# A change to a kernel

A Trainium2 kernel in Tile. Each change is traced through the code before it is run; then its result is given, and at the end why.

## The inputs

From the reference program:

~~~python
D_MODEL = 2048
BATCH = 1
SEQ = 256
DEPTH = 2
HEAD_DIM = 128
N_HEADS = D_MODEL // HEAD_DIM
N_HEADS_FOX = N_HEADS // 2
N_HEADS_DIL = N_HEADS - N_HEADS_FOX
DILATED_PATTERNS = ((128, 1), (512, 4), (2048, 16))
N_HEADS_NSA = N_HEADS
N_KV_NSA = 4
CMP_BLOCK = 32
CMP_STRIDE = 16
SLC_BLOCK = 64
N_SELECT = 16
WINDOW_NSA = 512
Q_BLOCK = 128
NSA_Q_BLOCK = 32
ROPE_THETA = 500000.0
ROPE_DIM = HEAD_DIM // 4
D_FF = 4 * D_MODEL
EPS = 1e-6
NEG = -1e30
FORCED_SCORE = 1e9
SCALE = HEAD_DIM ** -0.5
N_EVEN = (DEPTH + 1) // 2
N_ODD = DEPTH // 2
FOX_W = N_HEADS_FOX * HEAD_DIM
DIL_W = N_HEADS_DIL * HEAD_DIM
EVEN_IN = 4 * FOX_W + N_HEADS_FOX + 3 * DIL_W
Q_NSA_W = N_HEADS_NSA * HEAD_DIM
KV_NSA_W = N_KV_NSA * HEAD_DIM
ODD_IN = Q_NSA_W + 6 * KV_NSA_W + 3 * N_HEADS_NSA
kernel_name = 'hybrid_fox_dilated_nsa_trunk'
_drawn_inputs = setup_inputs
def setup_inputs(seed: int = 0) -> dict:
    key = jax.random.key(seed)
    keys = iter(jax.random.split(key, 40))
    def nrm(shape, scale):
        return jax.random.normal(next(keys), shape, jnp.float32) * scale
    def gain(shape):
        return 1.0 + 0.02 * jax.random.normal(next(keys), shape, jnp.float32)
    D = D_MODEL
    return {
        'x': nrm((BATCH, SEQ, D), 1.0),
        'ln_mix_g': gain((DEPTH, D)),
        'ln_mlp_g': gain((DEPTH, D)),
        'w_mlp_up': nrm((DEPTH, D, D_FF), D ** -0.5),
        'w_mlp_down': nrm((DEPTH, D_FF, D), D_FF ** -0.5),
        'even_w_in': nrm((N_EVEN, D, EVEN_IN), D ** -0.5),
        'even_b_f': nrm((N_EVEN, N_HEADS_FOX), 0.1),
        'even_w_out': nrm((N_EVEN, FOX_W + DIL_W, D), (FOX_W + DIL_W) ** -0.5),
        'even_g_q_fox': gain((N_EVEN, HEAD_DIM)),
        'even_g_k_fox': gain((N_EVEN, HEAD_DIM)),
        'even_g_q_dil': gain((N_EVEN, HEAD_DIM)),
        'even_g_k_dil': gain((N_EVEN, HEAD_DIM)),
        'odd_w_in': nrm((N_ODD, D, ODD_IN), D ** -0.5),
        'odd_w_out': nrm((N_ODD, Q_NSA_W, D), Q_NSA_W ** -0.5),
        'odd_phi_k_pe': nrm((N_ODD, CMP_BLOCK, HEAD_DIM), 0.1),
        'odd_phi_k_w1': nrm((N_ODD, CMP_BLOCK * HEAD_DIM, HEAD_DIM), (CMP_BLOCK * HEAD_DIM) ** -0.5),
        'odd_phi_k_w2': nrm((N_ODD, HEAD_DIM, HEAD_DIM), HEAD_DIM ** -0.5),
        'odd_phi_v_pe': nrm((N_ODD, CMP_BLOCK, HEAD_DIM), 0.1),
        'odd_phi_v_w1': nrm((N_ODD, CMP_BLOCK * HEAD_DIM, HEAD_DIM), (CMP_BLOCK * HEAD_DIM) ** -0.5),
        'odd_phi_v_w2': nrm((N_ODD, HEAD_DIM, HEAD_DIM), HEAD_DIM ** -0.5),
        'odd_g_q': gain((N_ODD, HEAD_DIM)),
        'odd_g_kc': gain((N_ODD, HEAD_DIM)),
        'odd_g_ks': gain((N_ODD, HEAD_DIM)),
        'odd_g_kw': gain((N_ODD, HEAD_DIM)),
    }
def setup_inputs(seed=0):
    import zlib
    import numpy as np
    out = dict(_drawn_inputs(seed))
    spreads = {}
    factors = {'ln_mix_g': 5.054,
     'even_b_f': 4.992,
     'even_g_q_fox': 8.0,
     'even_g_k_fox': 8.0,
     'even_g_q_dil': 8.0,
     'even_g_k_dil': 8.0,
     'odd_phi_k_pe': 8.0,
     'odd_phi_v_pe': 7.899,
     'odd_g_q': 8.0,
     'odd_g_kc': 8.0,
     'odd_g_ks': 8.0,
     'odd_g_kw': 8.0}
    for name, (base, spread) in spreads.items():
        noise = np.random.default_rng([zlib.crc32(name.encode()), seed]).standard_normal(out[name].shape)
        drawn = base * np.exp(spread * noise) if base else spread * noise
        out[name] = jnp.asarray(drawn.astype(out[name].dtype))
    for name, factor in factors.items():
        out[name] = (out[name] * factor).astype(out[name].dtype)
    return out
~~~

## The kernel

This version passes the check below. Parts that the changes do not touch are left out, as marked.

~~~python
import math
from contextlib import ExitStack
import numpy as np
import concourse.bass as bass
import concourse.tile as tile
from concourse import mybir
from concourse._compat import with_exitstack
F32 = mybir.dt.float32
F32R = mybir.dt.float32r
AF = mybir.ActivationFunctionType
ALU = mybir.AluOpType
AX = mybir.AxisListType
S = 256
D = 2048
DFF = 8192
HD = 128
KT = D // 128
NT = KT // 2
ROOM = 2
NB = D // 512
EPS = 1e-6
NEG = -1e30
SCALE = HD ** -0.5
NCMP = 15
ROPE = 32
FOX_W = 1024
class Layout:
    def __init__(self, items):
        self.at, n = {}, 0
        for name, w in items:
            self.at[name] = (n, w)
            n += w
        self.width = n
    def __call__(self, t, name):
        a, w = self.at[name]
        return t[:, a:a + w]
ROPED = ("qd", "kd", "oq", "oks", "okw", "okc")
VEC = Layout(
# ... lines 39 to 41 left out
ROWS = Layout([("row_" + n, ROPE) for n in ROPED] + [("swp_" + n, ROPE) for n in ROPED])
CON = Layout([("mask", 384), ("lc", 384), ("mc", 2 * NCMP), ("m01", 2 * NCMP)])
ROT = Layout([("cos", 2 * ROPE), ("sin", 2 * ROPE), ("cosc", ROPE), ("sinc", ROPE), ("triu", 256)])
def constants():
    c = {CON: np.zeros((128, CON.width), np.float32), ROT: np.zeros((128, ROT.width), np.float32)}
    def put(name, a):
        for lay in c:
            if name in lay.at:
                at, w = lay.at[name]
                c[lay][:a.shape[0], at:at + w] = a
    inv = (1.0 / (np.float32(500000.0) ** (np.arange(0, ROPE, 2, dtype=np.float32) / np.float32(ROPE)))).astype(np.float32)
    def tables(pos):
        ang = pos.astype(np.float32)[:, None] * inv
        cs, sn = np.cos(ang).astype(np.float32), np.sin(ang).astype(np.float32)
        return np.concatenate([cs, cs], 1), np.concatenate([-sn, sn], 1)
# ... lines 57 to 59 left out
    a, b = tables(np.tile(np.arange(NCMP) * 16 + 31, 4))
# ... lines 61 to 66 left out
    def lc(dist):
        n = ((dist >= 0) & (dist <= 128)).astype(int)
        n += (dist >= 0) & (dist % 4 == 0) & (dist // 4 <= 128)
        n += (dist >= 0) & (dist % 16 == 0) & (dist // 16 <= 128)
        return np.where(n > 0, np.log(np.maximum(n, 1)), NEG).astype(np.float32)
# ... lines 72 to 78 left out
class Task:
    def __init__(self, gen):
        self.gen, self.ready, self.when, self.kind, self.done = gen, 0, None, None, False
class Background:
    APART = {"s": 4, "t": 3, "o": 5, "d": 3}
    def __init__(self):
        self.tasks, self.t, self.last = [], 0, {}
    def spawn(self, gen, delay=2):
        task = Task(gen)
        task.ready = self.t + delay
        self.tasks.append(task)
        return task
    def step(self, task):
        try:
            wait = next(task.gen)
            wait, task.kind = wait if isinstance(wait, tuple) else (wait, None)
            task.ready, task.when = (self.t, wait) if callable(wait) else (self.t + wait, None)
        except StopIteration:
            task.done = True
            self.tasks.remove(task)
    def slot(self, room=1):
        self.t += 1
        for task in sorted(self.tasks, key=lambda x: x.ready):
            k = task.kind
            if (room and task.ready <= self.t and (task.when is None or task.when())
                    and (k is None or self.last.get(k, -99) + self.APART[k] <= self.t)):
                if k:
                    self.last[k] = self.t
                self.step(task)
                room -= 1
    def need(self, *tasks):
        while any(not x.done for x in tasks):
            self.slot()
@with_exitstack
def trunk_kernel(ctx: ExitStack, tc: tile.TileContext, x, w_up, w_down, even_w_in, even_w_out,
                 odd_w_in, odd_w_out, k_w1, k_w2, v_w1, v_w2, vec, rows, con, rot_in, ident_in, out):
    nc = tc.nc
    pool = ctx.enter_context(tc.tile_pool(name="sb", bufs=1))
    psum = ctx.enter_context(tc.tile_pool(name="ps", bufs=1, space=bass.MemoryType.PSUM))
    ctx.enter_context(tc.manual_schedule())
    def sb(name, shape, dt=F32):
        return pool.tile(shape, dt, name=name)
    bank = [psum.tile([128, 512], F32, name=f"bank{i}") for i in range(8)]
# ... lines 122 to 127 left out
    NRAW, NHL = 3, 4
# ... lines 129 to 131 left out
    T = [sb(f"t{i}", [128, 1024]) for i in range(10)]
    SQ = [sb(f"sq{i}", [128, 512]) for i in range(2)]
    NHT = 8
    WARM = 2
    SM = [sb(f"sm{i}", [128, 384]) for i in range(NHT)]
# ... lines 137 to 145 left out
    def load_x(a, b):
        nc.sync.dma_start(xs[:, :, a * 128:b * 128], xv[:, :, a * 128:b * 128])
    def load_tables():
        nc.scalar.dma_start(T[8][:, :ROWS.width], rows)
        nc.scalar.dma_start(T[9][:, :ROT.width], rot_in)
        nc.scalar.dma_start(cons, con)
# ... lines 152 to 159 left out
    def chunk(pieces):
        chunks.append(pieces)
        return len(chunks) - 1
    def weight_chunk(w, k0, nk, segs):
        width = sum(n for _, n in segs)
        pieces, at = [], 0
        for c0, n in segs:
            src = w[k0 * 128:(k0 + nk) * 128, c0:c0 + n].rearrange("(k p) c -> p k c", p=128)
            pieces.append((nk, width, at, n, src))
            at += n
        return chunk(pieces)
    X_WITH = {(0, 0): (0, 2), (0, 1): (2, 4), (1, 0): (4, 8), (2, 0): (8, 12), (2, 1): (12, 16)}
    def load(c):
        r = raw[c % NRAW]
        for k0 in range(2 if c <= 2 else 1):
            if (c, k0) in X_WITH:
                load_x(*X_WITH[c, k0])
            for nk, width, at, n, src in chunks[c]:
                dst = r[:, :nk * width].rearrange("p (k c) -> p k c", k=nk)[:, :, at:at + n]
                ks = slice(k0, k0 + 1) if c <= 2 else slice(0, nk)
                nc.sync.dma_start(dst[:, ks], src[:, ks])
    def split(u):
        c, off, cols, gen, _ = units[u]
        r = raw[c % NRAW][:, off:off + cols]
        h, lo = wh[u % NHL][:, :cols], wl[u % NHL][:, :cols]
        for i in (range(0, cols, 512) if u == 0 else (None,)):
            at = slice(i, i + 512) if u == 0 else slice(0, cols)
            nc.scalar.activation(h[:, at], r[:, at], AF.Copy)
            if u:
                yield
            nc.vector.tensor_tensor(lo[:, at], r[:, at], h[:, at], ALU.subtract)
        left[c] -= 1
    left = []
    def run():
# ... lines 194 to 197 left out
        def loads():
            nonlocal loaded
            while loaded < len(chunks) and (loaded < NRAW or left[loaded - NRAW] == 0):
                load(loaded)
                loaded += 1
        def ahead(u):
            return split(u) if u < len(units) and units[u][4] else iter(())
        loads()
        first = norms[0].tasks[0]
        for u in range(NHL - 1):
            if not first.done:
                bg.step(first)
            for _ in ahead(u):
                pass
            loads()
        load_tables()
        for u, (c, _, _, gen, is_split) in enumerate(units):
            rest = ahead(u + NHL - 1)
            next(rest, None)
            for _ in gen(u):
                bg.slot(2 if u < NT else ROOM)
                next(rest, None)
            for _ in rest:
                pass
            if not is_split:
                left[c] -= 1
            loads()
    def a_units(w, segs, lhs, kts, evac, banks, pre=None, nk=4):
# ... lines 226 to 228 left out
        for i0 in range(0, len(kts), nk):
            group = kts[i0:i0 + nk]
            assert group == list(range(group[0], group[0] + nk))
            ci = weight_chunk(w, group[0], nk, segs)
            step = per if ci else 1
            for j0 in range(0, nk, step):
                ks = group[j0:j0 + step]
                def gen(u, ks=ks, per=step, first=(i0 + j0 == 0), last=(i0 + j0 + step >= len(kts))):
# ... lines 237 to 243 left out
                    if first or last:
                        for hf in range(2):
                            o = bks[hf]
                            for n, k in enumerate(ks):
                                st = first and n == 0
                                nc.tensor.matmul(o, lhs(k, 0, hf), h[:, n], start=st, stop=False)
                                nc.tensor.matmul(o, lhs(k, 0, hf), lo[:, n], start=False, stop=False)
                                nc.tensor.matmul(o, lhs(k, 1, hf), h[:, n], start=False,
                                                 stop=last and n == len(ks) - 1)
                                if n < len(ks) - 1:
                                    yield
                            if last:
                                evac(hf, o)
                            yield
                    else:
                        for n, k in enumerate(ks):
                            for i, (part, w_) in enumerate(((0, h), (0, lo), (1, h))):
                                for hf in range(2):
                                    nc.tensor.matmul(bks[hf], lhs(k, part, hf), w_[:, n], start=False, stop=False)
                                    if 2 * i + hf in (2, 5):
                                        yield
                units.append((ci, j0 * width, step * width, gen, True))
    def wide_units(w, segs, lhs, evac, banks, pre):
        for i0 in range(0, KT, 2):
            ci = weight_chunk(w, i0, 2, segs)
            for k in (i0, i0 + 1):
                def gen(u, k=k):
                    pre([k])
                    h, lo = wh[u % NHL], wl[u % NHL]
                    for cb in range(2):
                        at = slice(cb * 512, cb * 512 + 512)
                        for hf in range(2):
                            o = banks[2 * cb + hf]
                            nc.tensor.matmul(o, lhs(k, 0, hf), h[:, at], start=k == 0, stop=False)
                            nc.tensor.matmul(o, lhs(k, 0, hf), lo[:, at], start=False, stop=False)
                            nc.tensor.matmul(o, lhs(k, 1, hf), h[:, at], start=False, stop=k == KT - 1)
                            if k == KT - 1:
                                evac(cb, hf, o)
                            yield
                units.append((ci, (k - i0) * 1024, 1024, gen, True))
    def t_units(w, c0, m, rhs, evac, pre):
        ci = weight_chunk(w, 0, KT, [(c0, m)])
        def gen(u):
# ... lines 287 to 290 left out
            for k in range(KT):
                nc.tensor.matmul(o, h[:, k], rhs(k), start=k == 0, stop=False)
                nc.tensor.matmul(o[:, :S], lo[:, k], rhs(k)[:, :S], start=False, stop=k == KT - 1)
                if k % 4 == 3 and k < KT - 1:
                    yield
            a, b = T[8][:m, 0:S], T[8][:m, S:2 * S]
            nc.scalar.activation(a, o[:, S:], AF.Copy)
            nc.vector.tensor_tensor(b, o[:, :S], a, ALU.add)
            def turn():
                t = rotate("tp", bank[3:5])
                for hf in range(2):
                    nc.tensor.transpose(t[:, hf * m:(hf + 1) * m], b[:, hf * 128:(hf + 1) * 128], ident[:m, :m])
                for hf in range(2):
                    evac(hf, t[:, hf * m:(hf + 1) * m])
                yield 2
# ... lines 306 to 308 left out
    turned = []
    def blocks(dst, src):
        nc.vector.transpose(dst.rearrange("p (q j i) -> p q j i", q=4, j=4), src.rearrange("p (j q i) -> p q j i", j=4, q=4))
    def across(dst, src, a):
        for q in range(4):
            nc.sync.dma_start(dst[32 * q:32 * q + 32].rearrange("i (s a c) -> i s a c", a=4, c=128)[:, :, a],
                              src[32 * a:32 * a + 32].rearrange("i (s q c) -> i s q c", q=4, c=128)[:, :, q])
    class Norm:
        def __init__(self, name, gain):
            self.gain = gain
            self.ss = sb("ss_" + name, [128, 2, NB])
            self.r = sb("r_" + name, [128, 6])
            self.r2 = sb("r2_" + name, [128, 2])
            self.tasks = {}
            self.rtask = None
        def square(self, n, hf):
            nc.scalar.activation(SQ[hf], xs[:, hf, n * 512:(n + 1) * 512], AF.Square,
                                 accum_out=self.ss[:, hf, n:n + 1])
        def stats(self):
            r = self.r
            nc.vector.tensor_reduce(r[:, 2:4], self.ss, AX.X, ALU.add)
            nc.vector.tensor_scalar(r[:, 2:4], r[:, 2:4], 1.0 / D, EPS, op0=ALU.mult, op1=ALU.add)
            nc.gpsimd.tensor_tensor(r[:, 0:2], r[:, 2:4], nhalf[:, 0:2], ALU.pow)
            nc.vector.tensor_scalar(r[:, 2:4], r[:, 0:2], HD ** -0.5, None, op0=ALU.mult)
            nc.vector.tensor_scalar(r[:, 4:6], r[:, 0:2], -1.0, None, op0=ALU.mult)
            nc.vector.tensor_tensor(self.r2, r[:, 0:2], r[:, 0:2], ALU.mult)
        def transpose(self, n, banks):
            for m in range(2):
                b = banks[m]
                for i in range(2):
                    for hf in range(2):
                        k = 4 * n + 2 * m + i
                        nc.tensor.transpose(b[:, i * S + hf * 128:i * S + hf * 128 + 128],
                                            xs[:, hf, k * 128:(k + 1) * 128], ident)
                for i in range(2):
                    k = 4 * n + 2 * m + i
                    g = self.gain[:, k:k + 1]
                    nc.scalar.activation(xT[:, k, 0], b[:, i * S:(i + 1) * S], AF.Copy, scale=g)
                    nc.vector.scalar_tensor_tensor(xT[:, k, 1], b[:, i * S:(i + 1) * S], g, xT[:, k, 0],
                                                   op0=ALU.mult, op1=ALU.subtract)
                yield 2
        def rows(self):
            if not self.rtask.done:
                bg.need(self.rtask)
            return self.r
        def start(self, n, banks, delay):
            self.tasks[n] = bg.spawn(self.transpose(n, banks), delay)
# ... lines 356 to 365 left out
                if j < 4:
                    x_, g, h, lo = self.tile_parts(d, n, j)
                    nc.scalar.activation(h, x_, AF.Copy, scale=g)
                if j:
                    x_, g, h, lo = self.tile_parts(d, n, j - 1)
                    nc.vector.scalar_tensor_tensor(lo, x_, g, h, op0=ALU.mult, op1=ALU.subtract)
                yield 1
        def tile_parts(self, d, n, j):
            k = 4 * n + j
            return (d.rearrange("p (s j t) -> p j s t", s=8, j=4)[:, j], self.gain[:, k:k + 1],
                    *(xT[:, k, part].rearrange("p (s t) -> p s t", s=8) for part in range(2)))
        def put(self, n, turned_, banks):
            if n < turned_:
                self.tasks[n] = bg.spawn(self.turn(n), 2)
            else:
                self.start(n, banks, 4)
        def need(self, ks):
            for n in {k // 4 for k in ks}:
                bg.need(self.tasks[n])
    norms = [Norm("a0", v_("gmix0")), Norm("m0", v_("gmlp0")), Norm("a1", v_("gmix1")), Norm("m1", v_("gmlp1"))]
    def xl(k, part, hf):
        return xT[:, k, part, hf * 128:(hf + 1) * 128]
    def xr(k):
        return xT[:, k].rearrange("p a t -> p (a t)")
    rot = {"main": 0, "tp": 0, "s": 0, "sq": 0}
    def rotate(name, of):
        rot[name] += 1
        return of[(rot[name] - 1) % len(of)]
    owner = {}
    class Prep:
        def __init__(self, norm, src, dst, col, rope, free=None, late=0):
            self.late = late
            self.norm, self.src, self.dst, self.col, self.rope = norm, src, dst, col, rope
            self.ms = rotate_stat()
            self.free, self.task = free, None
        def evac(self, hf, ps):
            r = self.norm.rows()
            if hf == 0 and self.src.name in owner:
                bg.need(owner[self.src.name])
            q = self.src[:, hf * 512:(hf + 1) * 512]
            sq = SQ[hf]
            nc.scalar.activation(q, ps, AF.Copy, scale=r[:, hf:hf + 1])
            nc.scalar.activation(sq, ps, AF.Square, scale=r[:, 2 + hf:3 + hf])
            nc.vector.tensor_reduce(self.ms[:, hf * 4:hf * 4 + 4], sq.rearrange("p (h d) -> p h d", h=4), AX.X, ALU.add)
            if hf == 1:
                self.task = owner[self.src.name] = bg.spawn(self.rest(), 2 + self.late)
        def rest(self):
            ms = self.ms
            nc.vector.tensor_scalar(ms, ms, EPS, None, op0=ALU.add)
            nc.gpsimd.tensor_tensor(ms, ms, nhalf, ALU.pow)
            yield 4, "d"
            for hf in range(2):
                q = self.src[:, hf * 512:(hf + 1) * 512].rearrange("p (h d) -> p h d", h=4)
                f = ms[:, hf * 4:hf * 4 + 4, None].to_broadcast([128, 4, HD])
                nc.vector.tensor_tensor(q, q, f, ALU.mult)
                if self.rope is not None:
                    rope(q, self.rope[0][:, hf], self.rope[1][:, hf], 128)
                if hf == 0:
                    yield 3, "d"
            yield 4
            yield (self.free or (lambda: True))
            yield from self.turn()
        def turn(self):
            for hf in range(2):
                blocks(self.dst[:, hf * 512:(hf + 1) * 512], self.src[:, hf * 512:(hf + 1) * 512])
            yield 2
            for a in range(4):
                across(self.src, self.dst, a)
                yield 3
            yield 8
            nc.scalar.activation(self.dst.rearrange("p (j s t) -> p j s t", j=4, s=8),
                                 self.src.rearrange("p (s j t) -> p j s t", s=8, j=4), AF.Copy,
                                 **({} if self.col is None else {"scale": self.col}))
            yield 2
    class Gate(Prep):
        def __init__(self, norm, src, dst):
            super().__init__(norm, src, dst, None, None)
        def evac(self, hf, ps):
            r = self.norm.rows()
            if hf == 0 and self.src.name in owner:
                bg.need(owner[self.src.name])
            nc.scalar.activation(self.src[:, hf * 512:(hf + 1) * 512], ps, AF.Exp, scale=r[:, 4 + hf:5 + hf])
            if hf == 1:
                self.task = owner[self.src.name] = bg.spawn(self.rest(), 2)
        def rest(self):
            for hf in range(2):
                q = self.src[:, hf * 512:(hf + 1) * 512]
                nc.vector.tensor_scalar(q, q, 1.0, 3.0e38, op0=ALU.add, op1=ALU.min)
                for i in range(0, 512, 128):
                    nc.vector.reciprocal(q[:, i:i + 128], q[:, i:i + 128])
                    yield 2, "d"
            yield 4
            yield from self.turn()
    msn = [0]
    MS = [sb(f"ms{i}", [128, 8]) for i in range(4)]
    def rotate_stat():
        msn[0] += 1
        return MS[(msn[0] - 1) % 4]
    def rope(q, ct, st, rows):
        nh = q.shape[1]
        a, b = ab[0][:rows, :nh], ab[1][:rows, :nh]
        cb = ct[:rows, None, :].to_broadcast([rows, nh, ROPE])
        nc.vector.tensor_tensor(a, q[:, :, :ROPE], cb, ALU.mult)
        for i in range(2):
            sb_ = st[:rows, None, i * 16:i * 16 + 16].to_broadcast([rows, nh, 16])
            nc.vector.tensor_tensor(b[:, :, i * 16:i * 16 + 16], q[:, :, 16 - i * 16:32 - i * 16], sb_, ALU.mult)
        nc.vector.tensor_tensor(q[:, :, :ROPE], a, b, ALU.add)
    rt, cols = {}, {}
    def tables():
        cs_, rw = T[9], T[8]
        for n in ROPED[:5]:
            rt[n] = (sb("rc_" + n, [128, 2, ROPE]), sb("rs_" + n, [128, 2, ROPE]))
            for t, base, g in zip(rt[n], ("cos", "sin"), ("row_", "swp_")):
                nc.vector.tensor_tensor(t, ROT(cs_, base).rearrange("p (h d) -> p h d", h=2),
                                        ROWS(rw, g + n)[:, None, :].to_broadcast([128, 2, ROPE]), ALU.mult)
        rt["okc"] = (sb("rc_okc", [128, 1, ROPE]), sb("rs_okc", [128, 1, ROPE]))
        nc.vector.tensor_tensor(rt["okc"][0][:, 0], ROT(cs_, "cosc"), ROWS(rw, "row_okc"), ALU.mult)
        nc.vector.tensor_tensor(rt["okc"][1][:, 0], ROT(cs_, "sinc"), ROWS(rw, "swp_okc"), ALU.mult)
        cc = sb("colsc", [128, 4])
        nc.vector.scalar_tensor_tensor(cc[:, 0:1], v_("gqf"), SCALE, v_("gkf"), op0=ALU.mult, op1=ALU.mult)
        nc.vector.tensor_scalar(cc[:, 1:2], v_("col_qd"), SCALE, None, op0=ALU.mult)
        nc.vector.tensor_scalar(cc[:, 2:3], v_("col_oq"), SCALE, None, op0=ALU.mult)
        nc.vector.tensor_copy(triu, ROT(cs_, "triu"))
        cols.update(fox=cc[:, 0:1], qd=cc[:, 1:2], oq=cc[:, 2:3],
                    kd=v_("col_kd"), oks=v_("col_oks"), okw=v_("col_okw"), okc=v_("col_okc"))
    free_ht = list(range(NHT))
    def scores(s, qT, kT, bias=None):
        nc.tensor.matmul(s[:, 0:128], qT[:, 0:128], kT[:, 0:128], start=True, stop=bias is None)
        if bias is not None:
            for p in range(2):
                nc.tensor.matmul(s[:, 0:128], bias(0, p), triu[:, 0:128], start=False, stop=p == 1)
        nc.tensor.matmul(s[:, 128:384], qT[:, 128:256], kT, start=True, stop=bias is None, skip_group_check=True)
        if bias is not None:
            for p in range(2):
                nc.tensor.matmul(s[:, 128:384], bias(0, p), triu, start=False, stop=False, skip_group_check=True)
            for p in range(2):
                nc.tensor.matmul(s[:, 256:384], bias(1, p), triu[:, 0:128], start=False, stop=p == 1, skip_group_check=True)
    def softmax(s, mask, sm, st, gate=None):
        for hf, (a, b) in enumerate(((0, 128), (128, 384))):
            nc.vector.tensor_tensor_reduce(sm[:, a:b], s[:, a:b], mask[:, a:b], -1.0, 3.0e38, ALU.add, ALU.min,
                                           st[:, hf:hf + 1])
            nc.scalar.activation(sm[:, a:b], sm[:, a:b], AF.Exp, bias=st[:, hf:hf + 1], scale=-1.0,
                                 accum_out=st[:, 2 + hf:3 + hf])
        yield 2
        nc.vector.reciprocal(st[:, 4:6], st[:, 2:4])
        if gate is not None:
            nc.vector.tensor_tensor(st[:, 4:6], st[:, 4:6], gate, ALU.mult)
        for hf, (a, b) in enumerate(((0, 128), (128, 384))):
            nc.vector.tensor_scalar(sm[:, a:b], sm[:, a:b], st[:, 4 + hf:5 + hf], None, op0=ALU.mult)
    def transposed(sm, pt):
        b = rotate("tp", bank[3:5])
        for i in range(3):
            nc.tensor.transpose(b[:, i * 128:(i + 1) * 128], sm[:, i * 128:(i + 1) * 128], ident)
        nc.scalar.activation(pt, b[:, :384], AF.Copy)
    def values(o, v, h, pt, first, last):
        nc.tensor.matmul(o, v[:, h * 128:(h + 1) * 128], pt[:, 0:256], start=first, stop=False)
        nc.tensor.matmul(o[:, 128:256], v[:, 512 + h * 128:512 + (h + 1) * 128], pt[:, 256:384], start=False, stop=last)
    def parts(head, ps, gate=None):
        if gate is not None:
            t = SQ[head % 2][:, 0:S]
            nc.vector.tensor_tensor(t, ps, gate, ALU.mult)
            ps = t
        nc.scalar.activation(big[:, head, 0], ps, AF.Copy)
        yield 1
        nc.vector.tensor_tensor(big[:, head, 1], ps, big[:, head, 0], ALU.subtract)
    heads = {}
    n0 = norms[0]
    def start0():
        for n in range(NB):
            n0.start(n, (bank[4 + 2 * (n % 2)], bank[5 + 2 * (n % 2)]), max(0, 14 * n - 10))
        def rest():
            for n in range(NB):
                for hf in range(2):
                    n0.square(n, hf)
                yield 8
            n0.stats()
            yield 2
            tables()
        n0.rtask = bg.spawn(rest(), 16)
    start0()
    main3 = lambda: (rotate("main", bank[0:3]), rotate("main", bank[0:3]))
    nlf = [sb(f"nlf{p}", [128, 2, 8], F32R) for p in range(2)]
    def evac_fa(hf, ps):
        z = stat[hf]
        nc.vector.scalar_tensor_tensor(z[:, 0:8], ps, n0.r[:, hf:hf + 1], v_("bf"), op0=ALU.mult, op1=ALU.add)
        nc.vector.tensor_scalar(z[:, 8:16], z[:, 0:8], -1.0, None, op0=ALU.mult)
        nc.vector.tensor_tensor(z[:, 8:16], z[:, 8:16], z[:, 0:8], ALU.min)
        nc.vector.tensor_scalar(z[:, 0:8], z[:, 0:8], 0.0, None, op0=ALU.min)
        nc.scalar.activation(z[:, 8:16], z[:, 8:16], AF.Exp)
        nc.scalar.activation(z[:, 8:16], z[:, 8:16], AF.Ln, bias=1.0)
        nc.vector.tensor_tensor(z[:, 0:8], z[:, 8:16], z[:, 0:8], ALU.subtract)
        nc.vector.tensor_copy(nlf[0][:, hf], z[:, 0:8])
        nc.vector.tensor_tensor(nlf[1][:, hf], z[:, 0:8], nlf[0][:, hf], ALU.subtract)
    def in_proj(segs, evac, norm, nk=4):
        return a_units(W, segs, xl, list(range(KT)), evac, main3, norm.need, nk=nk)
    def plain(norm, dst, then=None):
        def evac(hf, ps):
            nc.scalar.activation(dst[:, hf * 512:(hf + 1) * 512], ps, AF.Copy, scale=norm.rows()[:, hf:hf + 1])
            if hf == 1 and then:
                then()
        return evac
    def even_head(kind, i, head, qT, kT, v, preps, gate):
        yield (lambda: all(p.task and p.task.done for p in preps) and turned[0].done and free_ht), "s"
        t = free_ht.pop(0)
        s = rotate("s", bank[5:7])
        if kind == "fox":
            scores(s, qT, kT, lambda tt, p: nlf[p][:, tt, head:head + 1].to_broadcast([128, 128]))
        else:
            scores(s, qT, kT)
        yield from softmax(s, c_("mask") if kind == "fox" else c_("lc"), SM[t], stat[t])
        yield 6, "t"
        transposed(SM[t], SM[t])
        yield 7
        yield (lambda: gate is None or gate and gate[0].task and gate[0].task.done), "o"
        o = bank[7][:, (head % 2) * 256:(head % 2) * 256 + 256]
        values(o, v, i, SM[t], True, True)
        yield from parts(head, o, gate and gate[0].dst[:, i * S:(i + 1) * S])
        free_ht.append(t)
    W = even_w_in
    qs = [T[0], T[1]]
    nblk = 0
    for kind, base, h0 in (("fox", 0, 0), ("dil", 4 * FOX_W + 8, 8)):
        for blk in range(2):
            qT, kT, v = (T[2], T[3], T[6]) if nblk % 2 == 0 else (T[4], T[5], T[7])
            nblk += 1
            preps, evacs = [], []
            for j, (dst, nm) in enumerate(((qT, "q"), (kT, "k"))):
                def evac(hf, ps, j=j, dst=dst, nm=nm, preps=preps, kind=kind, blk=blk):
                    if hf == 0:
                        n0.rows()
                        if kind == "dil":
                            bg.need(*[heads[blk * 4 + i] for i in range(4)])
                        if kind == "fox":
                            p = Prep(n0, qs[j], dst, cols["fox"] if nm == "q" else None, None, late=14 if j and blk == 0 else 0)
                        else:
                            p = Prep(n0, qs[j], dst, cols[nm + "d"], rt[nm + "d"])
                        preps.append(p)
                    preps[j].evac(hf, ps)
                evacs.append(evac)
                if nblk > 1:
                    in_proj([(base + j * FOX_W + blk * 512, 512)], evac, n0)
            if nblk == 1:
                wide_units(W, [(0, 512), (FOX_W, 512)], xl, lambda cb, hf, ps, evacs=evacs: evacs[cb](hf, ps), bank[0:4], n0.need)
            if nblk == 1:
                t_units(W, 4 * FOX_W, 8, xr, evac_fa, n0.need)
            gate = [] if kind == "fox" else None
            def then(kind=kind, blk=blk, h0=h0, qT=qT, kT=kT, v=v, preps=preps, gate=gate):
                for i in range(4):
                    head = h0 + blk * 4 + i
                    heads[head] = bg.spawn(even_head(kind, i, head, qT[:, i * S:(i + 1) * S], kT[:, i * S:(i + 1) * S], v, preps, gate), 1 + i)
            in_proj([(base + 2 * FOX_W + blk * 512, 512)], plain(n0, v, then), n0)
            if kind == "fox":
                def gate_evac(hf, ps, blk=blk, gate=gate):
                    if hf == 0:
                        gate.append(Gate(n0, qs[1], T[8 + blk]))
                    gate[0].evac(hf, ps)
                in_proj([(3 * FOX_W + blk * 512, 512)], gate_evac, n0)
    def out_proj(w, ready, norm, passes, turned_):
        def bl(k, part, hf):
            return big[:, k, part, hf * 128:(hf + 1) * 128]
        for first, last in passes:
            for n in range(NB):
                def evac(hf, ps, n=n, last=last):
                    xd = xs[:, hf, n * 512:(n + 1) * 512]
                    nc.vector.tensor_tensor(xd, ps, xd, ALU.add)
                    if last < KT:
                        return
                    norm.square(n, hf)
                    if hf == 1:
                        norm.put(n, turned_, (bank[4 + 2 * (n % 2)], bank[5 + 2 * (n % 2)]))
                        if n == NB - 1:
                            norm.rtask = bg.spawn(stats(norm), 4)
                a_units(w, [(n * 512, 512)], bl, list(range(first, last)), evac, main3, ready)
    def stats(norm):
        norm.stats()
        yield 2
    def mlp(layer, norm, nxt):
        up, down = w_up[layer], w_down[layer]
        NBLK = DFF // 1024
        def hid(b):
            return big[:, (b % 2) * 8:(b % 2) * 8 + 8]
        def up_units(b):
            for g in range(2):
                def evac(hf, ps, g=g):
# ... lines 650 to 653 left out
                    def rest():
                        for a in range(4):
                            across(d, turned_, a)
                            yield 2
                        yield 20
                        nc.vector.scalar_tensor_tensor(d, d, 0.0, d, op0=ALU.max, op1=ALU.mult)
                        yield 2
                        q = d.rearrange("p (s j t) -> p j s t", s=8, j=4)
                        h, lo = (hid(b)[:, 4 * g:4 * g + 4, part].rearrange("p j (s t) -> p j s t", s=8) for part in range(2))
                        nc.scalar.activation(h, q, AF.Copy)
                        nc.vector.tensor_tensor(lo, q, h, ALU.subtract)
                        yield 1
                    if hf == 1:
                        heads["hid", b, g] = bg.spawn(rest(), 1)
                a_units(up, [(b * 1024 + g * 512, 512)], xl, list(range(KT)), evac,
                        lambda g=g: (bank[4 + 2 * g], bank[5 + 2 * g]), norm.need)
        def down_units(b):
            for n in range(NB):
                bks = (bank[2 * n], bank[2 * n + 1])
                def evac(hf, ps, n=n):
                    if n == 0 and hf == 0 and b == 0:
                        bg.need(norm.rtask)
                    xd = xs[:, hf, n * 512:(n + 1) * 512]
                    nc.vector.scalar_tensor_tensor(xd, ps, norm.r2[:, hf:hf + 1], xd, op0=ALU.mult, op1=ALU.add)
                    if b < NBLK - 1:
                        return
                    if nxt is not None:
                        nxt.square(n, hf)
                        if hf == 1:
                            m = 2 * ((n + 3) % 4)
                            nxt.put(n, 3, (bank[m], bank[m + 1]))
                            if n == NB - 1:
                                nxt.rtask = bg.spawn(stats(nxt), 4)
                    else:
                        nc.sync.dma_start(out[hf * 128:(hf + 1) * 128, n * 512:(n + 1) * 512], xd)
                a_units(down, [(n * 512, 512)],
                        lambda k, part, hf: hid(b)[:, k - 8 * b, part, hf * 128:(hf + 1) * 128],
                        list(range(8 * b, 8 * b + 8)), evac, lambda bks=bks: bks,
                        lambda ks: bg.need(*[heads["hid", b, g] for g in range(2)]))
        for b in range(NBLK):
# ... lines 694 to 697 left out
    def even_ready(ks):
        for k in ks:
            bg.need(heads[k])
# ... lines 701 to 703 left out
    W = odd_w_in
    Q_W, KV_W = 2048, 512
# ... lines 706 to 711 left out
    XA, XB = T[6], T[7]
# ... lines 713 to 720 left out
    def evac_gt(hf, ps):
        g = gates[:, hf]
        nc.scalar.activation(g, ps, AF.Exp, scale=n1.r[:, 4 + hf:5 + hf])
        nc.vector.tensor_scalar(g, g, 1.0, 3.0e38, op0=ALU.add, op1=ALU.min)
        nc.vector.reciprocal(g, g)
    comp, tok = {}, {}
    def compress_in(kind, src):
        pe = v_("pe" + kind)
        for m in range(2):
            b = rotate("tp", bank[3:5])
            for i in range(2):
                for hf in range(2):
                    g = 2 * m + i
                    nc.tensor.transpose(b[:, i * S + hf * 128:i * S + hf * 128 + 128],
                                        src[:, hf * 512 + g * 128:hf * 512 + (g + 1) * 128], ident)
            bv = b.rearrange("p (n l) -> p n l", l=16)
            for dst, at in ((XA, 0), (XB, 16)):
                nc.vector.tensor_tensor(dst[:, m * 512:(m + 1) * 512].rearrange("p (n l) -> p n l", l=16), bv,
                                        pe[:, None, at:at + 16].to_broadcast([128, 32, 16]), ALU.add)
            yield 2
    def phi_units(kind, w1):
        state = {}
        for half in range(2):
            ci = chunk([(16, 128, 0, 128, w1[half * 2048:(half + 1) * 2048].rearrange("(k p) c -> p k c", p=128))])
            def gen(u, half=half, ci=ci):
# ... lines 746 to 749 left out
                X = (XA, XB)[half].rearrange("p (g n l) -> p g n l", g=4, l=16)
                r = raw[ci % NRAW].rearrange("p (k c) -> p k c", c=128)
                for i in range(16):
                    nc.tensor.matmul(o, r[:, i], X[:, :, half:half + NCMP, i], start=half == 0 and i == 0,
                                     stop=half == 1 and i == 15)
                    if i % 8 == 7 and i < 15:
                        yield
                if half == 1:
                    comp[kind] = bg.spawn(compress_out(kind, o), 0)
                yield
            units.append((ci, 0, 2048, gen, False))
    def compress_out(kind, ps):
        tmp = T[8] if kind == "k" else T[7][:, 512:1024]
        u, p, th = tmp[:, 0:60], tmp[:, 64:124], tmp[:, 128:188]
        nc.scalar.activation(u, ps, AF.Copy)
        nc.vector.tensor_tensor(p, u, u, ALU.mult)
        nc.vector.tensor_scalar(p, p, 0.044715, 1.0, op0=ALU.mult, op1=ALU.add)
        nc.vector.tensor_tensor(p, p, u, ALU.mult)
        nc.scalar.activation(th, p, AF.Tanh, scale=math.sqrt(2.0 / math.pi))
        nc.vector.scalar_tensor_tensor(th, th, 1.0, u, op0=ALU.add, op1=ALU.mult)
        g = gel[kind]
        nc.vector.tensor_scalar(g.rearrange("p g n -> p (g n)"), th, 0.5, None, op0=ALU.mult)
# ... lines 772 to 789 left out
        nc.tensor.matmul(b[:60, :128], g.rearrange("p g n -> p (g n)"), w2["k"], start=True, stop=True)
        kn = tmp[:60, 256:384]
        sc = tmp[:60, 384:512]
        st = cst[0][:60]
        nc.scalar.activation(kn, b[:60, :128], AF.Copy)
        nc.scalar.activation(sc, b[:60, :128], AF.Square, scale=HD ** -0.5, accum_out=st[:, 0:1])
        nc.vector.tensor_scalar(st[:, 0:1], st[:, 0:1], EPS, None, op0=ALU.add)
        nc.gpsimd.tensor_tensor(st[:, 1:2], st[:, 0:1], nhalf[:60, 0:1], ALU.pow)
        nc.vector.tensor_scalar(kn, kn, st[:, 1:2], None, op0=ALU.mult)
        rope(kn[:, None, :], rt["okc"][0][:, 0], rt["okc"][1][:, 0], 60)
        yield 12, "t"
        b = rotate("tp", bank[3:5])
        nc.tensor.transpose(b[:, 0:60], kn, ident[:60, :60])
        nc.scalar.activation(kcT.rearrange("p g n -> p (g n)"), b[:, 0:60], AF.Copy, scale=cols["okc"])
    def odd_comp(g, qT, prep):
        yield (lambda: prep[0].task and prep[0].task.done and comp["k"].done and comp["v"].done and turned[1].done), "s"
        b = rotate("s", bank[5:7])[:, 0:128].rearrange("p (f h n) -> p f h n", f=2, h=4)
        c, st = cs, cst[g % 2]
        for hf in range(2):
            for h in range(4):
                nc.tensor.matmul(b[:, hf, h, 0:NCMP], qT[:, h * S + hf * 128:h * S + (hf + 1) * 128], kcT[:, g],
                                 start=True, stop=True, skip_group_check=True)
        cv = c[:, :, :, 0:NCMP]
        def bc(name):
            return c_(name).rearrange("p (f n) -> p f n", f=2)[:, :, None, :].to_broadcast([128, 2, 4, NCMP])
        def per(at):
            return st[:, at:at + 8].rearrange("p (f h) -> p f h", f=2)
        nc.vector.tensor_tensor(cv, b[:, :, :, 0:NCMP], bc("mc"), ALU.add)
        nc.vector.tensor_reduce(per(0), cv, AX.X, ALU.max)
        nc.vector.tensor_tensor(cv, cv, per(0)[:, :, :, None].to_broadcast([128, 2, 4, NCMP]), ALU.subtract)
        nc.scalar.activation(cv, cv, AF.Exp)
        nc.vector.tensor_tensor(cv, cv, bc("m01"), ALU.mult)
        nc.vector.tensor_reduce(per(0), cv, AX.X, ALU.add)
        nc.vector.tensor_scalar(st[:, 0:8], st[:, 0:8], 1e-30, None, op0=ALU.max)
        nc.vector.reciprocal(st[:, 0:8], st[:, 0:8])
        gt = gates.rearrange("p f (h b) -> p f h b", b=3)[:, :, 4 * g:4 * g + 4, 0]
        nc.vector.tensor_tensor(per(0), per(0), gt, ALU.mult)
        nc.vector.tensor_tensor(cv, cv, per(0)[:, :, :, None].to_broadcast([128, 2, 4, NCMP]), ALU.mult)
        yield 10, "t"
        t = rotate("tp", bank[3:5])
        for hf in range(2):
            nc.tensor.transpose(t[:, hf * 128:(hf + 1) * 128], c[:, hf].rearrange("p h n -> p (h n)"), ident)
        nc.scalar.activation(pcT[g % 2], t[:, :S], AF.Copy)
        yield 4
    def odd_head(g, i, qT, prep, ctask):
        head = 4 * g + i
        yield (lambda: prep[0].task and prep[0].task.done and kprep["s"].task.done and kprep["w"].task.done
               and len(free_ht) > 1), "s"
        ts_ = [free_ht.pop(0), free_ht.pop(0)]
        gt = gates.rearrange("p f (h b) -> p f h b", b=3)
        for br, kT in enumerate((ksT, kwT)):
            if br:
                yield 2, "s"
            s = rotate("s", bank[5:7])
            scores(s, qT[:, i * S:(i + 1) * S], kT[:, g * S:(g + 1) * S])
            yield from softmax(s, c_("mask"), SM[ts_[br]], stat[ts_[br]], gt[:, :, head, 1 + br])
        for br in range(2):
            yield 4, "t"
            transposed(SM[ts_[br]], SM[ts_[br]])
        yield 5
        yield (lambda: ctask.done and vdone), "o"
        o = bank[7][:, (head % 2) * 256:(head % 2) * 256 + 256]
        nc.tensor.matmul(o, vcz[g // 2][:, g % 2, i], pcT[g % 2], start=True, stop=False)
        values(o, vs, g, SM[ts_[0]], False, False)
        values(o, vw, g, SM[ts_[1]], False, True)
        yield from parts(head, o)
        free_ht.extend(ts_)
    kprep = {}
    def comp_block(kind, c0):
        src = qs[0 if kind == "k" else 1]
        def then():
            tok[kind] = bg.spawn(compress_in(kind, src), 2)
        in_proj([(c0, 512)], plain(n1, src, then), n1)
    comp_block("k", Q_W)
    t_units(W, Q_W + 6 * KV_W, 48, xr, evac_gt, n1.need)
    phi_units("k", k_w1)
    comp_block("v", Q_W + KV_W)
    def k_block(which, c0, dst, nm):
        def evac(hf, ps):
            if hf == 0:
                kprep[which] = Prep(n1, qs[which == "w"], dst, cols[nm], rt[nm])
            kprep[which].evac(hf, ps)
        in_proj([(c0, 512)], evac, n1)
# ... lines 873 to 875 left out
    def q_block(g):
        prep = []
        def evac(hf, ps):
            qT = qTs[g % 2]
            if hf == 0:
                prep.append(Prep(n1, qs[g % 2], qT, cols["oq"], rt["oq"],
                                 (lambda: all(heads[("o", 4 * (g - 2) + i)].done for i in range(4))) if g >= 2 else
                                 (lambda: comp["v"].done)))
            prep[0].evac(hf, ps)
            if hf == 1:
                ct = bg.spawn(odd_comp(g, qT, prep), 2)
                for i in range(4):
                    heads[("o", 4 * g + i)] = bg.spawn(odd_head(g, i, qT, prep, ct), 2 + i)
# ... lines 889 to 896 left out
    def odd_ready(ks):
        for k in ks:
            bg.need(heads[("o", k)])
# ... lines 900 to 902 left out
def packed_vectors(i):
    v = {VEC: np.zeros((128, VEC.width), np.float32), ROWS: np.zeros((128, ROWS.width), np.float32)}
    def put(name, a):
        lay = VEC if name in VEC.at else ROWS
        at, w = lay.at[name]
        v[lay][:, at:at + w] = a
# ... lines 909 to 922 left out
def kernel(**inputs):
# ... lines 924 to 937 left out
    }
    nc = _bacc.Bacc("TRN2", target_bir_lowering=False, num_devices=1)
    args = [nc.dram_tensor(f"in_{n}", a.shape, _mybir.dt.from_np(a.dtype), kind="ExternalInput").ap()
            for n, a in arrays.items()]
    args.append(nc.dram_tensor("out_x", (S, D), F32, kind="ExternalOutput").ap())
# ... lines 943 to 947 left out
~~~

## The check

Each version is built for the chip and then run in the instruction-level simulator with its race detector on. The run must end, and the outputs must be finite and agree with the reference within bounds. A version can fail by a data race, a semaphore race, a deadlock, NaN or inf, wrong values, a read of memory that it has not written, or a refusal by the build. The simulator fills memory that was never written with NaN and refuses most reads of bytes that still belong to an earlier tile. Tile gives a tile its slot at its first write; tiles of one tag take their slots in the order in which the code first writes them, while other ready work may be reordered; a deadlock over slots is found when the kernel is built.

## Change 1, to the kernel above

~~~diff
--- before.py
+++ after.py
@@ -393,8 +393,8 @@
         return of[(rot[name] - 1) % len(of)]
     owner = {}
     class Prep:
-        def __init__(self, norm, src, dst, col, rope, free=None, late=0):
-            self.late = late
+        def __init__(self, norm, src, dst, col, rope, free=None, paired=False, late=0):
+            self.paired, self.late = paired, late
             self.norm, self.src, self.dst, self.col, self.rope = norm, src, dst, col, rope
             self.ms = rotate_stat()
             self.free, self.task = free, None
@@ -406,11 +406,17 @@
             sq = SQ[hf]
             nc.scalar.activation(q, ps, AF.Copy, scale=r[:, hf:hf + 1])
             nc.scalar.activation(sq, ps, AF.Square, scale=r[:, 2 + hf:3 + hf])
-            nc.vector.tensor_reduce(self.ms[:, hf * 4:hf * 4 + 4], sq.rearrange("p (h d) -> p h d", h=4), AX.X, ALU.add)
+            if self.paired:
+                self.sums(hf)
             if hf == 1:
                 self.task = owner[self.src.name] = bg.spawn(self.rest(), 2 + self.late)
+        def sums(self, hf):
+            nc.vector.tensor_reduce(self.ms[:, hf * 4:hf * 4 + 4], SQ[hf].rearrange("p (h d) -> p h d", h=4), AX.X, ALU.add)
         def rest(self):
             ms = self.ms
+            if not self.paired:
+                for hf in range(2):
+                    self.sums(hf)
             nc.vector.tensor_scalar(ms, ms, EPS, None, op0=ALU.add)
             nc.gpsimd.tensor_tensor(ms, ms, nhalf, ALU.pow)
             yield 4, "d"
@@ -501,16 +507,19 @@
             for p in range(2):
                 nc.tensor.matmul(s[:, 256:384], bias(1, p), triu[:, 0:128], start=False, stop=p == 1, skip_group_check=True)
     def softmax(s, mask, sm, st, gate=None):
-        for hf, (a, b) in enumerate(((0, 128), (128, 384))):
+        halves = list(enumerate(((0, 128), (128, 384))))
+        for hf, (a, b) in halves:
             nc.vector.tensor_tensor_reduce(sm[:, a:b], s[:, a:b], mask[:, a:b], -1.0, 3.0e38, ALU.add, ALU.min,
                                            st[:, hf:hf + 1])
+        yield 1
+        for hf, (a, b) in halves:
             nc.scalar.activation(sm[:, a:b], sm[:, a:b], AF.Exp, bias=st[:, hf:hf + 1], scale=-1.0,
                                  accum_out=st[:, 2 + hf:3 + hf])
         yield 2
         nc.vector.reciprocal(st[:, 4:6], st[:, 2:4])
         if gate is not None:
             nc.vector.tensor_tensor(st[:, 4:6], st[:, 4:6], gate, ALU.mult)
-        for hf, (a, b) in enumerate(((0, 128), (128, 384))):
+        for hf, (a, b) in halves:
             nc.vector.tensor_scalar(sm[:, a:b], sm[:, a:b], st[:, 4 + hf:5 + hf], None, op0=ALU.mult)
     def transposed(sm, pt):
         b = rotate("tp", bank[3:5])
@@ -522,9 +531,8 @@
         nc.tensor.matmul(o[:, 128:256], v[:, 512 + h * 128:512 + (h + 1) * 128], pt[:, 256:384], start=False, stop=last)
     def parts(head, ps, gate=None):
         if gate is not None:
-            t = SQ[head % 2][:, 0:S]
-            nc.vector.tensor_tensor(t, ps, gate, ALU.mult)
-            ps = t
+            nc.vector.tensor_tensor(ps, ps, gate, ALU.mult)
+            yield 1
         nc.scalar.activation(big[:, head, 0], ps, AF.Copy)
         yield 1
         nc.vector.tensor_tensor(big[:, head, 1], ps, big[:, head, 0], ALU.subtract)
@@ -596,7 +604,7 @@
                         if kind == "dil":
                             bg.need(*[heads[blk * 4 + i] for i in range(4)])
                         if kind == "fox":
-                            p = Prep(n0, qs[j], dst, cols["fox"] if nm == "q" else None, None, late=14 if j and blk == 0 else 0)
+                            p = Prep(n0, qs[j], dst, cols["fox"] if nm == "q" else None, None, paired=blk == 0, late=14 * j * (1 - blk))
                         else:
                             p = Prep(n0, qs[j], dst, cols[nm + "d"], rt[nm + "d"])
                         preps.append(p)
@@ -817,7 +825,9 @@
         nc.vector.tensor_tensor(cv, b[:, :, :, 0:NCMP], bc("mc"), ALU.add)
         nc.vector.tensor_reduce(per(0), cv, AX.X, ALU.max)
         nc.vector.tensor_tensor(cv, cv, per(0)[:, :, :, None].to_broadcast([128, 2, 4, NCMP]), ALU.subtract)
+        yield 1
         nc.scalar.activation(cv, cv, AF.Exp)
+        yield 1
         nc.vector.tensor_tensor(cv, cv, bc("m01"), ALU.mult)
         nc.vector.tensor_reduce(per(0), cv, AX.X, ALU.add)
         nc.vector.tensor_scalar(st[:, 0:8], st[:, 0:8], 1e-30, None, op0=ALU.max)
@@ -825,7 +835,7 @@
         gt = gates.rearrange("p f (h b) -> p f h b", b=3)[:, :, 4 * g:4 * g + 4, 0]
         nc.vector.tensor_tensor(per(0), per(0), gt, ALU.mult)
         nc.vector.tensor_tensor(cv, cv, per(0)[:, :, :, None].to_broadcast([128, 2, 4, NCMP]), ALU.mult)
-        yield 10, "t"
+        yield 7, "t"
         t = rotate("tp", bank[3:5])
         for hf in range(2):
             nc.tensor.transpose(t[:, hf * 128:(hf + 1) * 128], c[:, hf].rearrange("p h n -> p (h n)"), ident)
~~~

### Trace

1. The hunks in order.
 - `Prep.__init__`: new keyword `paired=False`, placed before `late`.
 - `Prep.evac`/`sums`/`rest`: the `tensor_reduce` of `SQ[hf]` into `self.ms` stays in `evac` only if `paired`; otherwise it runs in the first step of `rest`. Touches SQ[0], SQ[1], MS.
 - `softmax`: `yield 1` between the two DVE reductions and the two Exp activations. Touches `sm`, `st`, score banks 5 and 6.
 - `parts`: the gated product is written back into `ps` (half of bank 7) instead of SQ[head % 2], then `yield 1`.
 - fox Prep call: `paired=blk == 0`, `late=14 * j * (1 - blk)`.
 - `odd_comp`: two `yield 1` around the Exp; `yield 10, "t"` becomes `yield 7, "t"`. Touches `cs`, `cst[g % 2]`, banks 3 and 4.

2. Arguments. `q_block` passes its lambda sixth, which is still `free`. `k_block` and dil pass five. Gate passes `None, None` and overrides `evac` and `rest`, so neither `paired` nor `sums` matters there. Fox passes `None, None` and then keywords. `late` is 14 for j=1, blk=0 and 0 otherwise, equal to the old expression. No call shown gives `late` by position.

3. The deferred read of SQ: can another writer reach SQ[hf] between the Square and `sums`? Printed writers are `Norm.square` and `Prep.evac`, since `parts` no longer writes it. `rest` is spawned at hf == 1 with delay 2.
 The close pair is `wide_units`, at k = 15: evacs are (cb0,hf0), (cb0,hf1), (cb1,hf0), (cb1,hf1), one yield apart. The second Prep writes SQ[0] one slot after the first Prep's SQ[1], before any `rest` with delay 2, and the k Prep's `rest` waits 16. These are exactly the fox blk 0 preps, and `paired` is True for both j, so the sums are emitted right after each Square. That closes.

4. Fox blk 1 with `paired` False. Q evacs hf0 and hf1 in the last unit of its `in_proj`; SQ[0] and SQ[1] are distinct. The next Prep evac belongs to k, at the end of another 16-tile `in_proj`. Its body for middle units yields twice per k tile, so roughly 30 slots separate them (`per` is in a left-out line of `a_units`, but the yields per k tile are printed). The q `rest` is ready after 2 slots, its first step has no kind and no `when`, and `slot` sorts by `ready`. A task that yields a number gets a later `ready`, one that yields a condition gets the current slot as its `ready`, and tasks whose `when` is false consume no room. So a waiting task is passed over by at most the handful of runnable tasks ahead of it. With ROOM = 2 the sums come within a few slots. After k come v and the gate, and Gate's Exp writes only `src`.

5. Dil and odd preps: same spacing. For dil, `evac` at hf == 0 first calls `bg.need` on heads, which only runs more slots before SQ is rewritten. In the odd layer `k_block` "s", "w" and the q blocks each have their own `in_proj`; lines 873-875 and 889-896, which order some of them, are left out, but each printed evac sits at the end of such a block.
 `Norm.square` as the other writer: n0's squares precede `stats`, and `norm.rows()` waits for `rtask` before any Prep evac. In `out_proj` squares run only when `last == KT`; that pass contracts over all later heads through `ready`, and those heads wait for `p.task.done`. So those sums precede the squares.

6. `ms` lifetime. `rotate_stat` hands out four in construction order, Gates included: q0 0, k0 1, gate 2, q1 3, k1 0. The first write to a given MS moves later, and the owner's `rest` still holds it only to its multiplications. k1's sums come after k0-era work several blocks earlier; q0's `rest` is complete because `owner[qs[0]]` is needed by q1's evac.

7. `softmax`: does a gap between reductions and Exp lose anything? Both DVE operations read `s` in the same step as the score matmuls, so the rotation over banks 5 and 6 is not lengthened. `sm` is SM[t], `st` is stat[t], and t was popped from `free_ht` and goes back only after `parts`. `evac_fa` borrows stat[0] and stat[1], but heads wait for `turned[0].done`. In `odd_head`, each branch holds its own `ts_` entry. The `halves` list is reusable. `yield from` passes 1 and 2 through, both without a kind.

8. `parts`, legality: VectorE `tensor_tensor` with in0 in PSUM, gate in SBUF, output in PSUM in float32. The Trainium skill's PSUM page allows VectorE to write 4-byte dtypes there and at most one PSUM tensor input; both hold. In-place at identical addresses, so each element is read before it is replaced. Shapes are [128,256] on both sides.
 The same page says VectorE writes leave `has_written` alone. Could a later matmul add onto the product? `values(o, ..., True, True)` starts with start=True over all 256 columns and then accumulates its second matmul in the same step. A neighbouring head's start clears bits of the whole bank, not data, and nothing accumulates on the finished half afterwards.

9. `parts`, lifetime of the half. Formerly a gated head left bank 7 after one DVE operation; now the ScalarE copy (slot t+1) and the subtraction (t+2) read it. "o" has APART 5, so head+1 starts at t+5 at the earliest, on the other half, and head+2 at t+10 on the same half. Under `bg.need` room is 1, so could the two short steps be delayed past t+10? They become ready at t+1 and, after stepping, one later; only tasks with earlier `ready` and true conditions go ahead, once each, while heads waiting for "o" are held by the kind spacing. Ten slots cover that.
 Can two heads of equal parity be adjacent? Fox heads 4 to 7 and dil heads 8 to 11 would have to overlap. Dil heads spawn only after three more `in_proj` blocks, near 90 slots, while Gate's eight reciprocals at 3 slots plus its turn take about 50, then four "o" turns. The overlap does not arise by this count.
 Across engines, PE on one half and ScalarE or VectorE on the other share a bank; Tile serializes same-bank pairs within a tensor, so no collision is left open.

10. `odd_comp`: `cs` is single, so is it overwritten by g+1 before the transposes of g? Minimum window was 10 slots, now 1+1+7 = 9, plus queueing at the added steps. g+1's write waits for its own Prep, whose evac follows another `in_proj`, about 30 slots later. Preps 0 and 1 could both be held by `comp["v"].done`, whose position relative to the q blocks is left out (889-896). For them the spread of starts is the deciding quantity, and the window is nearly the one that was there. The score bank b is read only in the first step. `cst[g % 2]` has alternate slots. The transposes read `c` after the final multiply in program order, and the 7 is pacing, since data waits come from Tile.

11. Progress: the loops in `need` end if each task's condition can come true. No new condition was added, only finite yields; `free_ht` pops and returns are unchanged.

12. Weighing. The riskiest new access is the deferred read of SQ in `rest`; `paired=blk == 0` covers the only back-to-back evacs, and whole `in_proj` blocks separate the others. Second is the longer hold of bank 7, covered by the "o" spacing of 5 and the two halves. A small doubt stays on `cs` through left-out ordering. The forecast is a pass.

Verdict before the run: it passes the check (chance of passing: 88 in 100).

### Result

The version passed the check.

## Why change 1 passed

A near version produced NaN or inf:

~~~text
NonfiniteError: ms0_139 has 16640 nan elements, 25.390625%
~~~

From that version to this one:

~~~diff
--- before.py
+++ after.py
@@ -532,7 +532,6 @@
     def parts(head, ps, gate=None):
         if gate is not None:
-            t = SQ[head % 2][:, 0:S]
-            nc.vector.tensor_tensor(t, ps, gate, ALU.mult)
-            ps = t
+            nc.vector.tensor_tensor(ps, ps, gate, ALU.mult)
+            yield 1
         nc.scalar.activation(big[:, head, 0], ps, AF.Copy)
         yield 1
~~~

The break point is the span that the change opens between `nc.scalar.activation(sq, ps, AF.Square, ...)` in `evac` and the deferred `self.sums(hf)` in `rest`. `SQ[hf]` must stay intact across it. This is kept by `nc.vector.tensor_tensor(ps, ps, gate, ALU.mult)`: the gated product stays in its half of `bank[7]`, so gated heads no longer write SQ. `paired=blk == 0` covers the back-to-back evacs of `wide_units`.

The near version still had `t = SQ[head % 2][:, 0:S]`. A gated head that ran in the span put signed products over two of a half's four 128-column groups. A negative sum plus EPS then went through `nc.gpsimd.tensor_tensor(ms, ms, nhalf, ALU.pow)`, a power named for -0.5, which likely gave the NaN. The count fits: 16640 is 25.390625% of 65536, the size of the broadcast `f` of [128, 4, HD] that `rest` reads for one half. Each MS value is counted 128 times there, so 130 of that half's 512 values were NaN. That is about half of the 256 values that two spoiled groups hold, as signed sums would give. One spoiled SQ tile is enough for this; whether the other was hit is not shown.

By rotation MS[0] belongs to q of block 0, which is paired, then to k of block 1, the likely victim: fox heads 0 to 3 wait on `gate[0].task.done`, and that k's evac waits on the same task through `owner`. In the earlier kernel the reduce followed the Square in the same step. The rule comes from the code.

The trace in hindsight. The forecast was right. Step 3 decided it: with "`parts` no longer writes it", the remaining printed SQ writers are `Norm.square` and `Prep.evac`, and `paired` covers the close pair. The near run shows how much rests on that clause, which step 12 leaves out when it credits only `paired` and the spacing of the blocks. Step 2 is loose on one call: fox's q passes `cols["fox"]`, not None, as `col`, which does not change the argument order. Recounted: MS order 0, 1, 2, 3, 0; the `cs` window 1 + 1 + 7 = 9. Steps 4, 5 and 10 leaned on left-out lines (`per` in `a_units`, the order of the q blocks), and step 9 estimated slots. The pass settles the doubts about `cs` and the longer hold of `bank[7]` for the simulated schedule; on a chip they are not run.

To carry over. When a reduction is moved from the step that fills a shared scratch tile into a later background step, list every writer of that tile, tasks of other heads included, and check that none can run in the new span.
